# Down-projection order: three sets of lag between product groups, with slot assignment, weight forms and load steps refitted

A Trainium2 kernel in raw Bass, reviewed for correctness before it was run.

## The reference

~~~python
import jax, jax.numpy as jnp
from jax import lax
import numpy as np
D_MODEL = 1024
BATCH = 1
SEQ = 2048
DEPTH = 1
D_MIX = D_MODEL
D_RG = D_MIX // 2
D_ML = D_MIX - D_RG
RG_BLOCKS = 8
RG_BLOCK_DIM = D_RG // RG_BLOCKS
RG_C = 8.0
ML_HEADS = 4
ML_HEAD_DIM = D_ML // ML_HEADS
ML_CHUNK = 64
CONV_WIDTH = 4
D_FF = 4 * D_MODEL
EPS = 1e-6
SPLIT_SIZES = (D_RG, D_RG, D_ML, D_ML, D_ML, D_ML, ML_HEADS, ML_HEADS)
D_IN = sum(SPLIT_SIZES)
kernel_name = "hymba_rglru_mlstm_sandwich_layer"
def rmsnorm(x, g):
    xf = x.astype(jnp.float32)
    y = xf * lax.rsqrt(jnp.mean(xf * xf, axis=-1, keepdims=True) + EPS) * g.astype(jnp.float32)
    return y.astype(x.dtype)
def causal_depthwise_conv(x, w, b):
    c = x.shape[-1]
    y = lax.conv_general_dilated(
        x, w[:, None, :].astype(x.dtype), window_strides=(1,),
        padding=[(CONV_WIDTH - 1, 0)], dimension_numbers=("NWC", "WIO", "NWC"),
        feature_group_count=c)
    return y + b.astype(x.dtype)
def rg_lru(x, gate_r_w, gate_r_b, gate_i_w, gate_i_b, lam):
    bsz, s, _ = x.shape
    xf = x.astype(jnp.float32)
    xb = xf.reshape(bsz, s, RG_BLOCKS, RG_BLOCK_DIM)
    r = jax.nn.sigmoid(jnp.einsum("bsgi,gij->bsgj", xb, gate_r_w.astype(jnp.float32)).reshape(bsz, s, D_RG)
                       + gate_r_b.astype(jnp.float32))
    i = jax.nn.sigmoid(jnp.einsum("bsgi,gij->bsgj", xb, gate_i_w.astype(jnp.float32)).reshape(bsz, s, D_RG)
                       + gate_i_b.astype(jnp.float32))
    log_a = -RG_C * r * jax.nn.softplus(-lam.astype(jnp.float32))
    a = jnp.exp(log_a)
    b_in = jnp.sqrt(-jnp.expm1(2.0 * log_a)) * (i * xf)
    def combine(c1, c2):
        a1, b1 = c1
        a2, b2 = c2
        return a1 * a2, a2 * b1 + b2
    _, h = lax.associative_scan(combine, (a, b_in), axis=1)
    return h
def mlstm_chunkwise(q, k, v, log_i, log_f):
    bsz, s, nh, dh = q.shape
    L = ML_CHUNK
    nc = s // L
    to_chunks = lambda t: t.reshape(bsz, nc, L, nh, dh).transpose(0, 3, 1, 2, 4)
    q = to_chunks(q) * (dh ** -0.5)
    k = to_chunks(k)
    v = to_chunks(v)
    log_i = log_i.reshape(bsz, nc, L, nh).transpose(0, 3, 1, 2)
    log_f = log_f.reshape(bsz, nc, L, nh).transpose(0, 3, 1, 2)
    bcum = jnp.cumsum(log_f, axis=-1)
    b_last = bcum[..., -1]
    w = b_last[..., None] - bcum + log_i
    m_loc = jnp.max(w, axis=-1)
    kw = jnp.exp(w - m_loc[..., None])
    c_loc = jnp.einsum("bhcl,bhcld,bhcle->bhcde", kw, k, v)
    n_loc = jnp.einsum("bhcl,bhcld->bhcd", kw, k)
    def step(carry, inp):
        c_st, n_st, m_st = carry
        c_l, n_l, m_l, bl = inp
        m_new = jnp.maximum(bl + m_st, m_l)
        s_old = jnp.exp(bl + m_st - m_new)
        s_new = jnp.exp(m_l - m_new)
        c_new = s_old[..., None, None] * c_st + s_new[..., None, None] * c_l
        n_new = s_old[..., None] * n_st + s_new[..., None] * n_l
        return (c_new, n_new, m_new), (c_st, n_st, m_st)
    init = (jnp.zeros((bsz, nh, dh, dh), jnp.float32),
            jnp.zeros((bsz, nh, dh), jnp.float32),
            jnp.zeros((bsz, nh), jnp.float32))
    xs = (c_loc.transpose(2, 0, 1, 3, 4), n_loc.transpose(2, 0, 1, 3),
          m_loc.transpose(2, 0, 1), b_last.transpose(2, 0, 1))
    _, (c_prev, n_prev, m_prev) = lax.scan(step, init, xs)
    c_prev = c_prev.transpose(1, 2, 0, 3, 4)
    n_prev = n_prev.transpose(1, 2, 0, 3)
    m_prev = m_prev.transpose(1, 2, 0)
    d_mat = bcum[..., :, None] - bcum[..., None, :] + log_i[..., None, :]
    causal = jnp.tril(jnp.ones((L, L), dtype=bool))
    d_mat = jnp.where(causal, d_mat, -jnp.inf)
    inter_log = bcum + m_prev[..., None]
    m_s = jnp.maximum(inter_log, jnp.max(d_mat, axis=-1))
    p = jnp.exp(d_mat - m_s[..., None])
    scores = jnp.einsum("bhcsd,bhcjd->bhcsj", q, k) * p
    inter_w = jnp.exp(inter_log - m_s)
    num = (jnp.einsum("bhcsj,bhcje->bhcse", scores, v)
           + inter_w[..., None] * jnp.einsum("bhcsd,bhcde->bhcse", q, c_prev))
    den = jnp.sum(scores, axis=-1) + inter_w * jnp.einsum("bhcsd,bhcd->bhcs", q, n_prev)
    h = num / jnp.maximum(jnp.abs(den), jnp.exp(-m_s))[..., None]
    return h.transpose(0, 2, 3, 1, 4).reshape(bsz, s, nh, dh)
def hybrid_mixer(u, w_in, rg_conv_w, rg_conv_b, rg_gate_r_w, rg_gate_r_b, rg_gate_i_w, rg_gate_i_b,
                 rg_lambda, ml_conv_w, ml_conv_b, ml_igate_b, ml_fgate_b, rg_out_gain, ml_out_gain, w_out):
    bsz, s, _ = u.shape
    proj = jnp.einsum("bsd,de->bse", u, w_in.astype(u.dtype))
    idx = np.cumsum(SPLIT_SIZES)[:-1].tolist()
    rg_x, rg_gate, ml_q, ml_k, ml_v, ml_o, ml_i, ml_f = jnp.split(proj, idx, axis=-1)
    rg_xc = causal_depthwise_conv(rg_x, rg_conv_w, rg_conv_b)
    h_rg = rg_lru(rg_xc, rg_gate_r_w, rg_gate_r_b, rg_gate_i_w, rg_gate_i_b, rg_lambda)
    y_rg = rmsnorm(h_rg * jax.nn.gelu(rg_gate.astype(jnp.float32)), rg_out_gain)
    qk = jax.nn.silu(causal_depthwise_conv(jnp.concatenate([ml_q, ml_k], axis=-1), ml_conv_w, ml_conv_b))
    q, k = jnp.split(qk.astype(jnp.float32), 2, axis=-1)
    hd = (bsz, s, ML_HEADS, ML_HEAD_DIM)
    log_i = ml_i.astype(jnp.float32) + ml_igate_b.astype(jnp.float32)
    log_f = jax.nn.log_sigmoid(ml_f.astype(jnp.float32) + ml_fgate_b.astype(jnp.float32))
    h_ml = mlstm_chunkwise(q.reshape(hd), k.reshape(hd), ml_v.astype(jnp.float32).reshape(hd), log_i, log_f)
    h_ml = jax.nn.sigmoid(ml_o.astype(jnp.float32)).reshape(hd) * h_ml
    y_ml = rmsnorm(h_ml, ml_out_gain.reshape(ML_HEADS, ML_HEAD_DIM)).reshape(bsz, s, D_ML)
    y = jnp.concatenate([y_rg, y_ml], axis=-1).astype(u.dtype)
    return jnp.einsum("bse,ed->bsd", y, w_out.astype(u.dtype))
def setup_inputs(seed: int = 0) -> dict:
    key = jax.random.key(seed)
    ks = jax.random.split(key, 24)
    f32 = jnp.float32
    nrm = lambda k, shape, scale: jax.random.normal(k, shape, f32) * scale
    gain = lambda k, shape: 1.0 + 0.02 * jax.random.normal(k, shape, f32)
    u = jax.random.uniform(ks[9], (DEPTH, D_RG), f32, 0.9, 0.999)
    p = u ** (1.0 / RG_C)
    rg_lambda = jnp.log(p) - jnp.log1p(-p)
    ml_fgate_b = jnp.linspace(3.0, 6.0, ML_HEADS, dtype=f32)[None, :] + nrm(ks[13], (DEPTH, ML_HEADS), 0.1)
    return {
        "x": jax.random.normal(ks[0], (BATCH, SEQ, D_MODEL), f32),
        "pre_mix_gain": gain(ks[1], (DEPTH, D_MODEL)),
        "w_in": nrm(ks[2], (DEPTH, D_MODEL, D_IN), D_MODEL ** -0.5),
        "rg_conv_w": nrm(ks[3], (DEPTH, CONV_WIDTH, D_RG), CONV_WIDTH ** -0.5),
        "rg_conv_b": nrm(ks[4], (DEPTH, D_RG), 0.02),
        "rg_gate_r_w": nrm(ks[5], (DEPTH, RG_BLOCKS, RG_BLOCK_DIM, RG_BLOCK_DIM), RG_BLOCK_DIM ** -0.5),
        "rg_gate_r_b": nrm(ks[6], (DEPTH, D_RG), 0.02),
        "rg_gate_i_w": nrm(ks[7], (DEPTH, RG_BLOCKS, RG_BLOCK_DIM, RG_BLOCK_DIM), RG_BLOCK_DIM ** -0.5),
        "rg_gate_i_b": nrm(ks[8], (DEPTH, D_RG), 0.02),
        "rg_lambda": rg_lambda,
        "ml_conv_w": nrm(ks[10], (DEPTH, CONV_WIDTH, 2 * D_ML), CONV_WIDTH ** -0.5),
        "ml_conv_b": nrm(ks[11], (DEPTH, 2 * D_ML), 0.02),
        "ml_igate_b": nrm(ks[12], (DEPTH, ML_HEADS), 0.1),
        "ml_fgate_b": ml_fgate_b,
        "rg_out_gain": gain(ks[14], (DEPTH, D_RG)),
        "ml_out_gain": gain(ks[15], (DEPTH, D_ML)),
        "w_out": nrm(ks[16], (DEPTH, D_MIX, D_MODEL), D_MIX ** -0.5),
        "post_mix_gain": gain(ks[17], (DEPTH, D_MODEL)),
        "pre_mlp_gain": gain(ks[18], (DEPTH, D_MODEL)),
        "mlp_w_up": nrm(ks[19], (DEPTH, D_MODEL, D_FF), D_MODEL ** -0.5),
        "mlp_w_down": nrm(ks[20], (DEPTH, D_FF, D_MODEL), D_FF ** -0.5),
        "post_mlp_gain": gain(ks[21], (DEPTH, D_MODEL)),
    }
def reference(x, pre_mix_gain, w_in, rg_conv_w, rg_conv_b, rg_gate_r_w, rg_gate_r_b, rg_gate_i_w,
              rg_gate_i_b, rg_lambda, ml_conv_w, ml_conv_b, ml_igate_b, ml_fgate_b, rg_out_gain,
              ml_out_gain, w_out, post_mix_gain, pre_mlp_gain, mlp_w_up, mlp_w_down, post_mlp_gain):
    h = x
    for l in range(DEPTH):
        u = rmsnorm(h, pre_mix_gain[l])
        mix = hybrid_mixer(u, w_in[l], rg_conv_w[l], rg_conv_b[l], rg_gate_r_w[l], rg_gate_r_b[l],
                           rg_gate_i_w[l], rg_gate_i_b[l], rg_lambda[l], ml_conv_w[l], ml_conv_b[l],
                           ml_igate_b[l], ml_fgate_b[l], rg_out_gain[l], ml_out_gain[l], w_out[l])
        h = h + rmsnorm(mix, post_mix_gain[l])
        v = rmsnorm(h, pre_mlp_gain[l])
        ff = jnp.square(jax.nn.relu(jnp.einsum("bsd,df->bsf", v, mlp_w_up[l].astype(v.dtype))))
        ff = jnp.einsum("bsf,fd->bsd", ff, mlp_w_down[l].astype(v.dtype))
        h = h + rmsnorm(ff, post_mlp_gain[l])
    return h
_drawn_inputs = setup_inputs
def setup_inputs(seed=0):
    import zlib
    import numpy as np
    out = dict(_drawn_inputs(seed))
    spreads = {}
    factors = {'rg_gate_r_b': 8.0,
     'rg_gate_i_b': 8.0,
     'ml_conv_b': 6.159,
     'ml_igate_b': 200.0,
     'rg_out_gain': 94.843,
     'ml_out_gain': 83.651,
     'post_mix_gain': 10.297,
     'pre_mlp_gain': 41.835,
     'post_mlp_gain': 55.589}
    for name, (base, spread) in spreads.items():
        noise = np.random.default_rng([zlib.crc32(name.encode()), seed]).standard_normal(out[name].shape)
        drawn = base * np.exp(spread * noise) if base else spread * noise
        out[name] = __import__('jax').numpy.asarray(drawn.astype(out[name].dtype))
    for name, factor in factors.items():
        out[name] = (out[name] * factor).astype(out[name].dtype)
    return out
~~~

## The kernel before

This version passed the check below.

Parts that the change does not touch are left out, as marked.

~~~python
import math
from contextlib import ExitStack
import concourse.bass as bass
from concourse import mybir
F32 = mybir.dt.float32
F32R = mybir.dt.float32r
ALU = mybir.AluOpType
ACT = mybir.ActivationFunctionType
ds = bass.ds
P = 128
D = 1024
SEQ = 2048
KT = D // P
NG = 4
CHUNK = 128
TILE = 512
NT = SEQ // TILE
CPT = TILE // CHUNK
NC = SEQ // CHUNK
STEPS = NG * NT
DFF = 4096
EPS = 1e-6
HD = 128
BIG = 1.0e30
SQRT_2_PI = math.sqrt(2.0 / math.pi)
LOG_SQRT_EPS = 0.5 * math.log(EPS)
EXP_CAP = 43.0
UNITS = ("q", "k", "v", "x", "o", "g")
W_COL = {"x": 0, "g": 512, "q": 1024, "k": 1536, "v": 2048, "o": 2560, "if": 3072}
K_ML_CONV, K_RG_CONV, K_QB, K_KB, K_XB, K_RB, K_IB, K_LAM, K_RG_GAIN, K_ML_GAIN, K_PRE_MLP, K_PRE_MIX = (
    0, 8, 12, 13, 14, 15, 16, 17, 18, 19, 20, 22)
PAR_ROWS = 96
RB = NG * CPT
LOG1P_TERMS = 8
class Sems:
    def __init__(self, nc, k, prefix, names, credit, going_on=None):
        self.base = STEPS if going_on else 0
        self.credit = credit + self.base
        self.by_name = dict(zip(names, going_on)) if going_on else {n: new_semaphore(nc, k, prefix + n) for n in names}
# ... lines 40 to 67 left out
def build_mixers(nc, a, k, block):
    with ExitStack() as ctx:
        def sb(name, shape, dt=F32):
            return ctx.enter_context(nc.sbuf_tensor("m_" + name, shape, dt))
        def sem(name):
            return new_semaphore(nc, k, "m_" + name)
# ... lines 74 to 78 left out
        with ExitStack() as first:
            x_first = [first.enter_context(nc.sbuf_tensor(f"m_x_first{i}", [P, D], F32)) for i in range(CPT)]
# ... lines 81 to 91 left out
        with ExitStack() as second:
            x_second = [second.enter_context(nc.sbuf_tensor(f"m_x_second{i}", [P, D], F32)) for i in range(CPT)]
# ... lines 94 to 132 left out
        with ExitStack() as whole:
            k["ps"] = whole.enter_context(nc.psum_tensor("o_ps", [P, 8, 512], F32))
        unit_ps = [ctx.enter_context(nc.psum_tensor(f"m_unit_ps{b}", [P, TILE], F32)) for b in range(3)]
        bank3, bank4, s_ps = (ctx.enter_context(nc.psum_tensor("m_" + n, [P, 512], F32))
                              for n in ("bank3", "bank4", "s_ps"))
        nd_ps = ctx.enter_context(nc.psum_tensor("m_nd_ps", [P, 2, 512], F32))
# ... lines 139 to 143 left out
        PE_S = "mm_q mm_k mm_v mm_x mm_o mm_g gate_mm tr_k tr_v tr_o s_mm st_mm num_mm ss_mm tr_y"
        ACT_S = ("xq xk xv xx xo xg so sq sk r ii ktok vtok g2 gt av th a2 iw s_old kw pm sb ysq on2 den2 rms yrg_hi yml_hi")
        DVE_S = ("front hist cq ck cx q_silu k_silu ix t1 bin hc h gu0 gu gg yrg0 yrg ss parg0 parg kw_arg qiw vkw sp "
# ... lines 147 to 183 left out
        U_PARTS = ((0, 3), (3, 6), (6, KT))
# ... lines 185 to 858 left out
        def _(dve):
# ... lines 860 to 871 left out
            def convolve(u, p, g):
                n = "qkx".index(u)
                ready("x" + u, p)
                ready("front", p)
# ... lines 876 to 898 left out
            def decay_arguments(m):
# ... lines 900 to 907 left out
                ready("parg0", m)
                nc.vector.tensor_tensor(p_t[:], p_t[:], k["mask"][:].unsqueeze(1).broadcast_to([P, CPT, P]), ALU.min).then_inc(s["parg"], 1)
            def silus(m):
                ready("sq", m)
# ... lines 912 to 979 left out
            def head_total(m):
                ready("den2", m)
                if isinstance(m, int):
                    dve.wait_ge(floor_made, min(m + 1, NT))
                nc.vector.tensor_tensor(den2[:], den2[:], k["floor"][:, ds(m * CPT, CPT)], ALU.max
                                        ).then_inc(s["dmax"], 1)
                dve.wait_ge(s["on2"], m * CPT + CPT + 1)
# ... lines 987 to 1001 left out
            def split_low(u, g):
                c = UNITS.index(u)
                dve.wait_ge(w_split[u], g * 2 + 3)
                nc.vector.tensor_tensor(w_lo[u][:], w_raw[c % 3][:], w_hi[u][:].bitcast(F32), ALU.subtract
# ... lines 1006 to 1028 left out
            def gate_absolute(p):
# ... lines 1030 to 1035 left out
                nc.vector.scalar_tensor_tensor(out=r_abs[:], in0=lf_row, scalar=-1.0, in1=lf_row,
                                               op0=ALU.mult, op1=ALU.max).then_inc(abs_made, 1)
            def gate_log1p(p):
                nonlocal count
                dve.wait_ge(z_made, p + 1)
                count = fold_log1p(nc, dve, own, count, r_z[:], r_s[:], r_t[:], r_abs[:])
            def chunk_locals(p):
                link(nc.vector.scalar_tensor_tensor(out=lf_row, in0=lf_row, scalar=0.0, in1=r_abs[:],
                                                    op0=ALU.min, op1=ALU.subtract))
                link(nc.vector.tensor_tensor_scan(b_row[:], ones_row[:], lf_row, 0.0, ALU.mult, ALU.add))
                link(nc.vector.tensor_tensor_scan(mloc_row[:], lf_row, li_row, -BIG, ALU.add, ALU.max))
                nc.vector.tensor_tensor(cv_row[:], li_row, b_row[:], ALU.subtract).then_inc(locals_made, 1)
            def chunk_maxima(p):
                dve.wait_ge(ends_tr, p + 1)
                link(nc.vector.tensor_copy(ends[:].rearrange("a h g c -> a (h g c)"), ends_ps))
                for g in range(NG):
                    link(nc.vector.tensor_tensor_scan(m_end[:, g, :], ends[:, 0, g, :], ends[:, 1, g, :],
                                                      m_carry[:, g:g + 1], ALU.add, ALU.max))
                link(nc.vector.tensor_copy(m_prev[:, :, 0], m_carry[:]))
                link(nc.vector.tensor_copy(m_carry[:], m_end[:, :, CPT - 1]))
                nc.vector.tensor_copy(m_prev[:, :, 1:CPT], m_end[:, :, 0:CPT - 1]).then_inc(prev_made, 1)
            def chunk_rows(p):
# ... lines 1058 to 1060 left out
                link(nc.vector.scalar_tensor_tensor(out=m_row[:], in0=b_row[:], scalar=m_prev_col[:], in1=mloc_row[:],
                                                    op0=ALU.add, op1=ALU.max))
                link(nc.vector.tensor_tensor(e1_row[:], b_row[:], m_row[:], ALU.subtract))
                link(nc.vector.tensor_scalar(e2_row[:], e1_row[:], m_prev_col[:], None, ALU.add))
                link(nc.vector.tensor_scalar(e3_row[:], m_row[:], -1.0, LOG_SQRT_EPS, ALU.mult, ALU.add))
                nc.vector.tensor_scalar(e3_row[:], e3_row[:], EXP_CAP, None, ALU.min).then_inc(rows_made, 1)
            def decay_rates():
                nonlocal count
                lam = k["par"][:, K_LAM * NG:(K_LAM + 1) * NG]
                dve.wait_ge(lam_act, 1)
                count = fold_log1p(nc, dve, own, count, lam_z[:], lam_s[:], lam_t[:], lam_o[:])
                link(nc.vector.tensor_scalar(lam_s[:], lam, -1.0, 0.0, ALU.mult, ALU.max))
                link(nc.vector.tensor_tensor(lam_s[:], lam_s[:], lam_o[:], ALU.add))
                link(nc.vector.tensor_scalar(k["rate"][:], lam_s[:], 8.0, None, ALU.mult))
# ... lines 1075 to 1209 left out
            lam_col = k["par"][:, K_LAM * NG:(K_LAM + 1) * NG]
            nc.vector.scalar_tensor_tensor(out=lam_abs[:], in0=lam_col, scalar=-1.0, in1=lam_col, op0=ALU.mult, op1=ALU.max
                                           ).then_inc(lam_dve, 1)
            dve.wait_ge(const_made, 8)
            first_period()
            gated_period(1, None, False)
            gated_period(2, 0, False)
            gated_period(3, 0, True)
            with dve.Fori(1, NG) as g:
                for t in range(NT):
                    p = g * NT + t
                    period(p, g, g + (-1 if t < 1 else 0), True, before=g + (-1 if t < 2 else 0), split=(t == NT - 1),
                           late=g + -1 if t == 0 else None)
            period(STEPS, NG, NG - 1, False, before=(STEPS - 2) // NT, late=NG - 1)
            head_low(STEPS - 1, NG - 1)
        k["pe_sems"] = [s[n] for n in PE_S.split()]
        k["act_sems"] = [s[n] for n in ACT_S.split()]
        k["dve_sems"] = [s[n] for n in DVE_S.split()]
        k["y_in"], k["y_in_base"] = u_out, 32 * len(U_PARTS) * 2
        k["xh_in"], k["xh_in_base"] = u_in, 32 * (STEPS - NT) // 2
        k["v_out"], k["v_out_base"] = [yrg_out, yml_out], 32 * (STEPS + 1)
        k["v_back"], k["v_back_base"] = [wif_in, bias_in], [32, 48]
        k["gains_in"], k["gains_in_base"] = par_in, 16 * 11
        k["w_split"] = [w_split[u] for u in UNITS] + [const_made, ident_made]
        k["w_split_base"] = [NG * 2] * 6 + [6, 0]
        k["fin_out"] = raw_first + k["x_in"] + [k["gates_out"]]
        k["fin_out_base"] = [32] * 3 + [32] * 4 + [16 * (NT - 1)]
        k["post_mlp_in"], k["post_mlp_in_base"] = rows_in, 16 * STEPS
        k["mixer_done"] = (s["yml_lo"], s.ready(STEPS - 1))
        k["y_stored"] = ((yrg_out, 32 * (STEPS + 1)), (yml_out, 32 * (STEPS + 1)))
class Tally:
    def __init__(self, sem, start):
        self.sem, self.start = sem, start
    def at(self, n):
        return self.sem, n + self.start
PRODUCTS = (("a11", "b11", 0, True), ("s3", "t3", 1, True), ("s2", "t2", 0, False), ("a22", "t4", 1, False),
            ("s1", "t1", 0, False), ("a12", "b21", 2, True), ("s4", "b22", 0, False))
FIRST_SET = (0, 5, 1, 2, 3, 4, 6)
EVERY_SET = tuple(range(7))
DOWN = {"a11": ("b11", 0, True, ("11",)), "s1": ("t1", 1, True, ("22",)), "s3": ("t3", 2, True, ("22",)),
        "s2": ("t2", 0, False, ("12", "21", "22")), "a12": ("b21", 3, True, ("11",)),
        "s4": ("b22", 1, False, ("12",)), "a22": ("t4", 2, False, ("21",))}
class DownOrder:
    USES = 4 * 8
    def __init__(self):
        sets = [[(p, s - 2 * DOWN[p][1]) for p in DOWN if 0 <= s - 2 * DOWN[p][1] < self.USES]
                for s in range(self.USES + 6)]
        placed = sorted((max(s, 1), list(DOWN).index(p) if s < 2 else 0, s, n, (p, u))
                        for s, products in enumerate(sets) for n, (p, u) in enumerate(products))
        self.products = [x[-1] for x in placed]
        self.set_of = [x[2] for x in placed]
        self.index = {pu: m for m, pu in enumerate(self.products)}
        other = {("a11", 1): "s3", ("s2", 1): "a22", ("a12", self.USES - 2): "a11", ("a12", self.USES - 1): "s2"}
        self.slot = [other.get(pu, pu[0]) for pu in self.products]
        self.loads, self.freed, seen = [], [], {}
        for m, slot in enumerate(self.slot):
            self.freed.append(seen[slot][-1] if slot in seen else None)
            seen.setdefault(slot, []).append(m)
            self.loads.append(len(seen[slot]))
        self.high_at, self.low_at = [], []
        for m in range(len(self.products)):
            free = -1 if self.freed[m] is None else self.freed[m]
            self.high_at.append(-1 if m < 4 else max(free, 0, self.high_at[-1]))
            self.low_at.append(-1 if m < 4 else max(min(self.high_at[m] + 2, m - 3), self.low_at[-1]))
        self.added, n = [], 0
        for p, u in self.products:
            n += len(DOWN[p][3])
            self.added.append(n)
        self.forms = [("a11", 0), ("s2", 0), ("s1", 0)]
        self.form_high_at, self.form_low_at = dict.fromkeys(self.forms, -1), dict.fromkeys(self.forms, -1)
        rest = [(3, ("s4", 0)), (9, ("s3", 0)), (12, ("a22", 0)), (20, ("a12", 0))]
        rest += [(self.index[p, 8 * c - 1] + 4, (p, c)) for c in range(1, 4) for p in DOWN]
        for at, form in sorted(rest):
            self.forms.append(form)
            self.form_low_at[form], self.form_high_at[form] = at, at - 1
        self.tiles = sorted((self.index["a12" if half else "a22", 24 + j], j, half) for j in range(8) for half in range(2))
    def at_step(self, when, m):
        return [n for n, x in enumerate(when) if x == m]
    def forms_at(self, when, m):
        return [f for f in self.forms if when[f] == m]
def build_output(nc, a, k, out, block):
    NB = 2
    TB = NC // NB
    HALVES = 2
    PAIRS = DFF // (2 * P)
    SETS = NB * PAIRS
    order = DownOrder()
    STEPS_DOWN, CHUNKS = len(order.products), 4
    with ExitStack() as ctx:
        base = k["u_at"]
        def at(kb, name, shape, dt=F32):
            return nc.alloc_sbuf_tensor_at("o_" + name, shape, dt, offset=base + int(kb * 1024))
        def sem(name):
            return new_semaphore(nc, k, "o_" + name)
        ctx.enter_context(nc.sbuf_tensor("o_arena", [P, 154 * 256], F32))
        y_hi, y_lo, xh, post_mix, pre_mlp = (k["o_" + n] for n in ("y_hi", "y_lo", "xh", "post_mix", "pre_mlp"))
        w_hi = [t[:].rearrange("p k f -> p (k f)") for t in k["w_hi"]] + [t[:] for t in k["w67_hi"]]
        w_lo = [t[:].rearrange("p k f -> p (k f)") for t in k["w_lo"]] + [t[:] for t in k["w67_lo"]]
        raw_a, raw_b = at(0, "raw_a", [P, 2, 4, 512]), at(32, "raw_b", [P, 2, 4, 512])
        t2_raw = at(124, "t2_raw", [P, 4, 512])
        vb_hi, vb_lo = at(16, "vb_hi", [P, 2, 4, 512], F32R), at(48, "vb_lo", [P, 2, 4, 512], F32R)
        b22_hi, b22_lo = at(80, "b22_hi", [P, 4, 512], F32R), at(88, "b22_lo", [P, 4, 512], F32R)
        def halves_of(tile):
            return [tile[:, 0:2], tile[:, 2:4]]
        def in_w(n):
            return [[t[2 * n + q].rearrange("p (k t) -> p k t", t=512) for q in range(2)] for t in (w_hi, w_lo)]
        form = {"b11": [halves_of(vb_hi[:, 0]), halves_of(vb_lo[:, 0])],
                "b21": [halves_of(vb_hi[:, 1]), halves_of(vb_lo[:, 1])],
                "b22": [halves_of(b22_hi[:]), halves_of(b22_lo[:])],
                "t3": in_w(0), "t2": in_w(1), "t4": in_w(2), "t1": in_w(3)}
        first_raw = {"b11": raw_a[:, 0], "t1": raw_a[:, 0], "t3": raw_a[:, 1], "b21": raw_b[:, 0], "t4": raw_b[:, 0],
                     "b22": raw_b[:, 1], "t2": t2_raw[:]}
        form2 = {"b11": [halves_of(at(32, "b11_hi2", [P, 4, 512], F32R)), halves_of(at(0, "b11_lo2", [P, 4, 512], F32R))],
                 "t3": [halves_of(at(40, "t3_hi2", [P, 4, 512], F32R)), halves_of(at(96, "t3_lo2", [P, 4, 512], F32R))]}
        form2 |= {PRODUCTS[n][1]: form[PRODUCTS[n - 2][1]] for n in range(2, 7)}
        slab, slab_sum = at(32, "slab", [P, 4, 512]), at(40, "slab_sum", [P, 4, 512])
        w_at = {"a11": 132, "a12": 136, "s3": 64, "s2": 68, "a22": 72, "s1": 76, "s4": 104}
        slot_hi = {n: at(w_at[n], n + "_hi", [P, 4, P], F32R) for n in w_at}
        slot_lo = {n: at(w_at[n] + 2, n + "_lo", [P, 4, P], F32R) for n in w_at}
        up_raw = [at(116 + 8 * b, f"up_raw{b}", [P, KT, 2 * P]) for b in range(2)]
        sums = {n: at(140 + 2 * i, n + "_sum", [P, 4, P]) for i, n in enumerate(("s3", "s1", "s2", "s4"))}
        block_at = {"c11": (8, 108), "c22": (10, 110), "c21": (12, 112), "c12": (14, 14), "s1": (150, 150),
                    "s2": (152, 152), "s4": (114, 114)}
        stage = {n: [at(kb[b], f"stage_{n}_{b}", [P, 512]) for b in range(2)] for n, kb in block_at.items()}
        h1_t = [at(96 + 4 * b, f"h1_t{b}", [P, D]) for b in range(2)]
# ... lines 1335 to 1339 left out
        acc = [[at(kb, f"acc{u}{half}", [P, D]) for half, kb in enumerate(pair)] for u, pair in enumerate(acc_at)]
        down_form = {"a11": form["b21"], "s2": form["b22"], "a12": form["b11"], "s1": form["t3"], "s4": form["t2"], "s3": form["t4"],
                     "a22": form["t1"]}
        landing = {"a11": at(56, "d_b11", [P, 4, 512]), "a12": at(48, "d_b21", [P, 4, 512]),
                   "s4": nc.alloc_sbuf_tensor_at("o_d_b22", [P, 4, 512], F32, offset=k["w_at"] + 8 * 4096)}
        down_raw = {p: halves_of(landing[p]) if p in landing else [lo.bitcast(F32) for lo in down_form[p][1]]
                    for p in down_form}
# ... lines 1347 to 1349 left out
        last_junk = at(140, "last_junk", [P, D])
        late_tiles = {NC - 2: "s1", NC - 1: "s4"}
        late_h1 = {i: at(w_at[slot], f"late_h1_{i}", [P, D]) for i, slot in late_tiles.items()}
        ps = k["ps"]
# ... lines 1354 to 1376 left out
        post_mlp_in = Tally(k["post_mlp_in"], k["post_mlp_in_base"])
        ff_in = {n: Tally(x, b) for n, x, b in zip(DOWN, y_in + xh_in + [t.sem for t in v_out] + [gains_in], (
            [y0 + TB // 2 * 32] * 2 + [xh0 + TB * 16] * 2 + [v_out[0].start + TB // 2 * 16] * 2 + [gains0 + 32]))}
        w_in = {"a11": late_in[0], "s2": late_in[1], "s1": later_in[0], "s4": later_in[1],
                "s3": Tally(form_in[0].sem, form_in[0].start + 4 * 32), "a22": Tally(form_in[1].sem, form_in[1].start + 3 * 32),
                "a12": Tally(up_in[0].sem, up_in[0].start + PAIRS * 16)}
        h1_out, rg_scale = [sem(f"h1_out{b}") for b in range(2)], sem("rg_scale")
        out_tiles = out[0].rearrange("(n p) d -> p n d", p=P)
# ... lines 1385 to 1391 left out
        sums_down = {"t1": k["wt_d"][:, 1, :, half_1], "t3": k["wt_d"][:, 1, :, half_2],
                     "t4": k["wt_d"][:, 0, :, half_1], "t2": k["wt_d"][:, 0, :, half_2]}
        ff_block = {"a11": "c22", "a12": "c12", "a22": "c11", "s1": "s1", "s2": "s2", "s3": "c21", "s4": "s4"}
        def order_of(S):
            return FIRST_SET if isinstance(S, int) and S == 0 else EVERY_SET
        def place(S, product):
            return order_of(S).index(product)
        def of_pair(b, name):
            f, d = int(name[1]) - 1, int(name[2]) - 1
# ... lines 1401 to 1426 left out
        def acc_of(p, u):
            return [acc[u % 8][2 - int(ij[0])][:, (int(ij[1]) - 1) * 512:int(ij[1]) * 512] for ij in DOWN[p][3]]
        def tile_of(u, half):
            return u // 4 * TB + half * 4 + u % 4
        @block.sync
        def _(sp):
# ... lines 1433 to 1446 left out
            def load_up(pair, b):
                sp.dma_start(up_raw[b][:], up[:, :, ds(pair * (2 * P), 2 * P)]).then_inc(up_in[b].sem, 16)
            def store_ff(S, b, B, part=tuple(DOWN)):
                sp.wait_ge(*squared.at((S + 1) * 4))
                sp.wait_ge(*ff_sum_made.at((S + 1) * 4))
                for p in part:
                    i = list(DOWN).index(p)
                    src = stage[ff_block[p]][b][:].rearrange("p (j o t) -> p j o t", o=1, t=P)
                    sp.dma_start(k["ff_d"][i, B][:, :, ds(S - PAIRS * B, 1), :], src).then_inc(ff_out[b].sem, 16)
# ... lines 1456 to 1463 left out
            def load_ff(m):
                p, u = order.products[m]
                if u == 24 and p == "a11":
                    for b in range(2):
                        sp.wait_ge(*ff_out[b].at(PAIRS * 7 * 16))
                if order.freed[m] is not None:
                    sp.wait_ge(*dn_mm.at(order.freed[m] + 1))
                slot, j = order.slot[m], u % 8
                src = k["ff_d"][list(DOWN).index(p), j // 4][:, j % 4, u // 8 * 4:u // 8 * 4 + 4, :]
                sp.dma_start(slot_lo[slot][:].bitcast(F32), src).then_inc(ff_in[slot].sem, 16)
            def load_down(p, c):
                name = DOWN[p][0]
                if c:
                    sp.wait_ge(*dn_mm.at(order.index[p, 8 * c - 1] + 1))
                if name[0] == "t":
                    sp.wait_ge(*slab_out.at(64 * (c + 2)))
# ... lines 1480 to 1482 left out
            def up_set(j, b, B):
                S = j * 2 + b
# ... lines 1485 to 1497 left out
                    load_form(1)
                if is_set(S, PAIRS - 1):
                    load_form(2)
                if not is_set(S, 0) and not is_set(S, SETS - 1):
                    store_ff(S - 1, 1 - b, 0 if is_set(S, PAIRS) else B)
                if is_set(S, PAIRS - 1):
                    for i in range(3, 7):
                        load_form(i)
                if is_set(S, PAIRS):
                    load_down("a11", 0)
                if is_set(S, PAIRS + 1):
                    load_down("s2", 0)
                if is_set(S, SETS - 1):
                    for p in range(2):
                        sp.wait_ge(*ff_out[p].at((PAIRS - 2) * 7 * 16))
                    for m in range(4):
                        sp.wait_ge(*up_mm.at(S * 7 + m + 1))
                        load_ff(m)
                    load_down("s1", 0)
                    store_ff(S - 1, 1 - b, B)
                    sp.wait_ge(*up_mm.at(SETS * 7))
            def down_step(m):
                for n in order.at_step(order.high_at, m):
                    load_ff(n)
                for p, c in order.forms:
                    if c and order.index[p, 8 * c - 1] == m:
                        load_down(p, c)
            load_up(0, 0)
            load_y(TB)
            load_y(TB + 1)
            for n in range(NC):
                if n + 2 < NC:
                    if n >= TB:
                        load_y(n + 2)
                    load_x(n + 2)
                if n > TB:
                    park_out(n - 1)
            sp.wait_ge(*form_lo_made.at(8))
            load_up(1, 1)
            set_loops(sp, up_set)
            for m in range(STEPS_DOWN):
                down_step(m)
                if m in (0, 4, 7, 14):
                    load_down({0: "s4", 4: "s3", 7: "a22", 14: "a12"}[m], 0)
                if 9 <= m <= 12:
                    store_ff(SETS - 1, 1, 1, tuple(DOWN)[2 * (m - 9):2 * (m - 8)])
                if m == 17:
                    for b in range(2):
                        sp.wait_ge(*ff_out[b].at(PAIRS * 7 * 16))
                    sp.dma_start(post_mlp[:], a["post_mlp_gain"][0].partition_broadcast(P)).then_inc(post_mlp_in.sem, 16)
                for i in late_tiles:
                    slot = late_tiles[i]
                    if m == order.index[slot, 31]:
                        _, j, half = order.tiles[i]
                        T = tile_of(j, half)
                        sp.wait_ge(*dn_mm.at(m + 1))
                        for b in range(2):
                            sp.wait_ge(h1_out[b], 16 * TB)
                        sp.dma_start(late_h1[i][:], out_tiles[:, T:T + 1, :]).then_inc(ff_in[slot].sem, 16)
            for i in late_tiles:
                _, j, half = order.tiles[i]
                T = tile_of(j, half)
                sp.wait_ge(s["fm"], s.ready(i))
                sp.dma_start(out_tiles[:, T:T + 1, :], acc[j][half][:]).then_inc(post_mlp_in.sem, 16)
            sp.wait_ge(*post_mlp_in.at(16 * (1 + len(late_tiles))))
        @block.gpsimd
        def _(pool):
            def add_final(i):
                _, j, half = order.tiles[i]
                T = tile_of(j, half)
                pool.wait_ge(s["fm"], s.ready(i))
                pool.dma_start(out_tiles[:, T:T + 1, :], acc[j][half][:], accum_op=ALU.add).then_inc(fin_out.sem, 16)
            def weight_sums(i, c, kt, rows, n):
                pool.dma_start(rows[:], w_down[:, :, 4 * c + kt, :]).then_inc(slab_in.sem, 16)
                pool.wait_ge(*slab_in.at(16 * (i + 1)))
                b11, b12, b21, b22 = rows[:, 1, half_1], rows[:, 1, half_2], rows[:, 0, half_1], rows[:, 0, half_2]
                pool.tensor_tensor(b11, b12, b11, ALU.subtract).then_inc(t_made.sem, 1)
                pool.wait_ge(*t_made.at(n + 1))
                pool.tensor_tensor(b12, b22, b12, ALU.subtract).then_inc(t_made.sem, 1)
                pool.wait_ge(*t_made.at(n + 2))
                pool.tensor_tensor(b22, b22, b11, ALU.subtract).then_inc(t_made.sem, 1)
                pool.wait_ge(*t_made.at(n + 3))
                pool.tensor_tensor(b21, b21, b22, ALU.subtract).then_inc(t_made.sem, 1)
                pool.wait_ge(*t_made.at(n + 4))
                pool.dma_start(k["wt_d"][:, :, 4 * c + kt, :], rows[:]).then_inc(slab_out.sem, 16)
            def form_sums(b11, b12, b21, b22, t1, t3, t2, t4, n):
                pool.tensor_tensor(t1, b12, b11, ALU.subtract).then_inc(t_made.sem, 1)
                pool.wait_ge(*t_made.at(n + 1))
                pool.tensor_tensor(t3, b22, b12, ALU.subtract).then_inc(t_made.sem, 1)
# ... lines 1587 to 1602 left out
            for kt in range(4):
                pool.wait_ge(*slab_out.at(16 * min(4 + kt, 6)))
                weight_sums(4 + kt, 0, kt, w_sum[kt % 2], 24 + 4 * kt)
            pool.wait_ge(*slot_lo_made.at(SETS * 7))
# ... lines 1607 to 1617 left out
        def _(pe):
# ... lines 1619 to 1654 left out
            def up_set(j, b, B):
                S = j * 2 + b
                for n, p in enumerate(order_of(S)):
                    w, v, bank, begins = PRODUCTS[p]
                    if is_set(S, 0) and w in ("s3", "s4"):
                        transposes(NC - 2 if w == "s3" else NC - 1)
                    pe.wait_ge(*slot_lo_made.at(S * 7 + (n + 1)))
                    if is_set(S, 0):
# ... lines 1663 to 1665 left out
                    if n == 0:
# ... lines 1667 to 1670 left out
                        else:
                            pe.wait_ge(*squared.at((S - 1) * 4))
                    if is_set(S, 0) and w == "a12":
                        pe.wait_ge(s["mix"], s.ready(NC - 1))
                    if w in ("s2", "a22", "s1"):
                        pe.wait_ge(*snap.at(S * 3 + ("s2", "a22", "s1").index(w) + 1))
                    if w == "s4":
                        pe.wait_ge(*joined.at(S * 3 + 2))
                    dst = ps[:, set_banks[b][bank], :]
# ... lines 1680 to 1682 left out
            def down_product(m):
                (p, u), sd = order.products[m], order.set_of[m]
                name, group, begins, into = DOWN[p]
                pe.wait_ge(*ff_lo_made.at(m + 1))
                if u % 8 == 0:
                    pe.wait_ge(*down_lo_made.at(2 * (order.forms.index((p, u // 8)) + 1)))
                if m == 0:
                    pe.wait_ge(*squared.at((SETS - 1) * 4))
                if sd == 3:
                    pe.wait_ge(*squared.at(SETS * 4))
                first = {0: "a11", 1: "s1", 2: "s3", 3: "a12"}[group]
                final = {0: "s2", 1: "s4", 2: "a22", 3: "a12"}[group]
                if not begins:
                    pe.wait_ge(*added.at(order.added[order.index[first, u]]))
                elif u >= 2:
                    pe.wait_ge(*added.at(order.added[order.index[final, u - 2]]))
                dst = ps[:, down_banks[sd % 2][group], :]
                (m_hi, m_lo), s_hi, s_lo = down_form[p], slot_hi[order.slot[m]], slot_lo[order.slot[m]]
# ... lines 1701 to 1717 left out
        def _(act):
# ... lines 1719 to 1750 left out
            def first_form(n, q):
# ... lines 1752 to 1758 left out
                if name[0] == "t":
                    act.wait_ge(*t_made.at(("t1", "t3", "t2", "t4").index(name) * 2 + (q + 1)))
                if n == 6:
                    ready("v", NC - 1)
# ... lines 1763 to 1770 left out
            def high_of_slot(S, j, b, n):
# ... lines 1772 to 1775 left out
                else:
                    act.wait_ge(*sum_made.at(S * 4 + (tuple(sums).index(name) + 1)))
                    src = sums[name][:]
                nc.scalar.activation(slot_hi[name][:], src, ACT.Copy).then_inc(slot_hi_made.sem, 1)
# ... lines 1780 to 1826 left out
            def up_set(j, b, B):
                S = j * 2 + b
# ... lines 1829 to 1852 left out
                if is_set(S, PAIRS + 1):
                    down_high("a11", 0)
                if is_set(S, SETS - 2):
                    down_high("s2", 0)
                if ahead:
                    second_form(1)
# ... lines 1859 to 1933 left out
            def down_step(m):
                for n in order.at_step(order.high_at, m):
                    ff_high(n)
                if m == 3:
# ... lines 1938 to 1958 left out
        def _(dve):
# ... lines 1960 to 2013 left out
            def slot_sum(S, j, b, n):
                a11, a12, a21, a22 = (of_pair(b, x) for x in ("a11", "a12", "a21", "a22"))
                name, x, y, op = (("s3", a11, a21, ALU.subtract), ("s1", a21, a22, ALU.add),
                                  ("s2", sums["s1"][:], a11, ALU.subtract), ("s4", a12, sums["s2"][:], ALU.subtract))[n]
                if n == 0:
                    if not is_set(S, 0):
# ... lines 2020 to 2043 left out
            def ff_sum(S, j, b, n):
                c11, c12, c21, c22 = (stage[x][b][:] for x in ("c11", "c12", "c21", "c22"))
                s1, s2, s4 = (stage[x][b][:] for x in ("s1", "s2", "s4"))
                dst, x, y, op = ((s1, c21, c11, ALU.add), (s2, s1, c22, ALU.subtract), (c21, c22, c21, ALU.subtract),
                                 (s4, c12, s2, ALU.subtract))[n]
                if n == 0:
                    dve.wait_ge(*squared.at(S * 4 + 3))
# ... lines 2051 to 2060 left out
            def down_low(p, c):
                hi, lo = down_form[p]
                count = 2 * order.forms.index((p, c))
                for q in range(2):
                    dve.wait_ge(*down_hi_made.at(count + q + 1))
# ... lines 2066 to 2072 left out
            def up_set(j, b, B):
                S = j * 2 + b
# ... lines 2075 to 2102 left out
                if is_set(S, PAIRS + 1):
                    down_low("a11", 0)
                if is_set(S, SETS - 2):
                    down_low("s2", 0)
                if ahead:
                    second_form(1)
# ... lines 2109 to 2177 left out
            def final(i):
# ... lines 2179 to 2185 left out
                if i in late_tiles:
                    scaled.then_inc(late_scaled, 1)
                    dve.wait_ge(late_scaled, i - (NC - len(late_tiles)) + 1 + after_mixers)
                    dve.wait_ge(*ff_in[late_tiles[i]].at(16 * (order.loads[order.index[late_tiles[i], 31]] + 1)))
                    nc.vector.tensor_tensor(acc[j][half][:], acc[j][half][:], late_h1[i][:], ALU.add).then_inc(s["fm"], 1)
                else:
# ... lines 2192 to 2230 left out
def new_semaphore(nc, k, name):
    return k["sems"].enter_context(nc.semaphore(name))
def hybrid_layer(nc, a, out):
    with ExitStack() as ctx:
        def sb(name, shape, dt=F32):
            return ctx.enter_context(nc.sbuf_tensor(name, shape, dt))
# ... lines 2237 to 2241 left out
        with ExitStack() as early:
            k["early"] = {n: early.enter_context(nc.sbuf_tensor("m_" + n, shape, dt)) for n, shape, dt in (
# ... lines 2244 to 2252 left out
        for name, n in (("raw_in_p", 3), ("raw_in_m", 3), ("raw_in_o", 2)):
            k[name] = [ctx.enter_context(nc.semaphore(f"{name}{i}")) for i in range(n)]
        mixer_consts = ctx.enter_context(ExitStack())
        def sb(name, shape, dt=F32):
            return mixer_consts.enter_context(nc.sbuf_tensor(name, shape, dt))
        k["u_at"] = nc.sbuf_base
        k |= {"u_hi": sb("u_hi", [P, 2, KT, TILE], F32R), "u_lo": sb("u_lo", [P, 2, KT, TILE], F32R)}
        with ExitStack() as later:
            for n in ("y_hi", "y_lo"):
                k["o_" + n] = [later.enter_context(nc.sbuf_tensor(f"o_{n}{b}", [P, KT, P], F32R)) for b in range(2)]
            k["o_post_mix"], k["o_pre_mlp"] = (later.enter_context(nc.sbuf_tensor("o_" + n, [P, D], F32))
                                               for n in ("post_mix", "pre_mlp"))
            k["o_xh"] = [later.enter_context(nc.sbuf_tensor(f"o_xh{b}", [P, D], F32)) for b in range(2)]
        k |= {
# ... lines 2267 to 2275 left out
            "x_in": [ctx.enter_context(nc.semaphore(f"x_in{i}")) for i in range(CPT)],
            "gates_out": ctx.enter_context(nc.semaphore("gates_out")),
            "gates_in": ctx.enter_context(nc.semaphore("gates_in")),
            "gate_w_in": ctx.enter_context(nc.semaphore("gate_w_in")),
# ... lines 2280 to 2284 left out
        k["uhi_d"] = nc.dram_tensor("uhi_d", [P, KT, SEQ], F32).ap()
        k["ulo_d"] = nc.dram_tensor("ulo_d", [P, KT, SEQ], F32).ap()
        k["gates_d"] = nc.dram_tensor("gates_d", [NT, 4 * NG, TILE], F32).ap()
        k["rows_d"] = nc.dram_tensor("rows_d", [2, NG * SEQ], F32).ap()
        k["yhi_d"] = nc.dram_tensor("yhi_d", [P, KT, SEQ], F32).ap()
        k["ylo_d"] = nc.dram_tensor("ylo_d", [P, KT, SEQ], F32).ap()
        k["v_d"] = nc.dram_tensor("v_d", [P, 2, KT, 512], F32).ap()
        k["t_d"] = nc.dram_tensor("t_d", [P, 4, 4, 512], F32).ap()
        k["ff_d"] = nc.dram_tensor("ff_d", [7, 2, P, 4, DFF // (2 * P), P], F32).ap()
        k["wt_d"] = nc.dram_tensor("wt_d", [P, 2, DFF // (2 * P), D], F32).ap()
# ... lines 2295 to 2298 left out
        k["w67_split"] = new_semaphore(nc, k, "w67_split")
# ... lines 2300 to 2303 left out
_INS = ["x", "pre_mix_gain", "w_in", "rg_conv_w", "rg_conv_b", "rg_gate_r_w", "rg_gate_r_b", "rg_gate_i_w",
        "rg_gate_i_b", "rg_lambda", "ml_conv_w", "ml_conv_b", "ml_igate_b", "ml_fgate_b", "rg_out_gain",
        "ml_out_gain", "w_out", "post_mix_gain", "pre_mlp_gain", "mlp_w_up", "mlp_w_down", "post_mlp_gain"]
_OUT = (1, SEQ, D)
def kernel(**inputs):
# ... lines 2309 to 2313 left out
    a = {n: nc.dram_tensor("in_" + n, arrays["in_" + n].shape, F32, kind="ExternalInput").ap() for n in _INS}
    out = nc.dram_tensor("out_0", _OUT, F32, kind="ExternalOutput").ap()
# ... lines 2316 to 2318 left out
~~~

## The change

The second MLP matmul runs as seven Strassen-Winograd products in four PSUM groups, and each group starts a fixed number of sets after the one before. The change lengthens that lag from two sets to three, so the weights of the later groups have more time to load and split after the up-projection. Short sets at the start and end borrow idle operand slots so that loads still run ahead of the matmuls. The a12 weights and the last gain vector are loaded later, to match their later first use.

~~~diff
--- before.py
+++ after.py
@@ -1251,16 +1251,17 @@
         "s4": ("b22", 1, False, ("12",)), "a22": ("t4", 2, False, ("21",))}
 class DownOrder:
     USES = 4 * 8
     def __init__(self):
-        sets = [[(p, s - 2 * DOWN[p][1]) for p in DOWN if 0 <= s - 2 * DOWN[p][1] < self.USES]
-                for s in range(self.USES + 6)]
+        sets = [[(p, s - 3 * DOWN[p][1]) for p in DOWN if 0 <= s - 3 * DOWN[p][1] < self.USES]
+                for s in range(self.USES + 9)]
         placed = sorted((max(s, 1), list(DOWN).index(p) if s < 2 else 0, s, n, (p, u))
                         for s, products in enumerate(sets) for n, (p, u) in enumerate(products))
         self.products = [x[-1] for x in placed]
         self.set_of = [x[2] for x in placed]
         self.index = {pu: m for m, pu in enumerate(self.products)}
-        other = {("a11", 1): "s3", ("s2", 1): "a22", ("a12", self.USES - 2): "a11", ("a12", self.USES - 1): "s2"}
+        other = {("a11", 1): "s3", ("s2", 1): "a22", ("a12", self.USES - 3): "s3", ("a12", self.USES - 2): "a11", ("a12", self.USES - 1): "s2"}
+        other |= {("a11", 2): "s4", ("s2", 2): "a12"}
         self.slot = [other.get(pu, pu[0]) for pu in self.products]
         self.loads, self.freed, seen = [], [], {}
         for m, slot in enumerate(self.slot):
             self.freed.append(seen[slot][-1] if slot in seen else None)
@@ -1269,17 +1270,17 @@
         self.high_at, self.low_at = [], []
         for m in range(len(self.products)):
             free = -1 if self.freed[m] is None else self.freed[m]
             self.high_at.append(-1 if m < 4 else max(free, 0, self.high_at[-1]))
-            self.low_at.append(-1 if m < 4 else max(min(self.high_at[m] + 2, m - 3), self.low_at[-1]))
+            self.low_at.append(-1 if m < 4 else max(min(self.high_at[m] + 2, m - 3), self.high_at[m], self.low_at[-1]))
         self.added, n = [], 0
         for p, u in self.products:
             n += len(DOWN[p][3])
             self.added.append(n)
         self.forms = [("a11", 0), ("s2", 0), ("s1", 0)]
         self.form_high_at, self.form_low_at = dict.fromkeys(self.forms, -1), dict.fromkeys(self.forms, -1)
-        rest = [(3, ("s4", 0)), (9, ("s3", 0)), (12, ("a22", 0)), (20, ("a12", 0))]
-        rest += [(self.index[p, 8 * c - 1] + 4, (p, c)) for c in range(1, 4) for p in DOWN]
+        rest = [(3, ("s4", 0)), (9, ("s3", 0)), (12, ("a22", 0)), (24, ("a12", 0))]
+        rest += [(min(self.index[p, 8 * c - 1] + 4, self.index[p, 8 * c] - 2), (p, c)) for c in range(1, 4) for p in DOWN]
         for at, form in sorted(rest):
             self.forms.append(form)
             self.form_low_at[form], self.form_high_at[form] = at, at - 1
         self.tiles = sorted((self.index["a12" if half else "a22", 24 + j], j, half) for j in range(8) for half in range(2))
@@ -1536,13 +1537,13 @@
             load_up(1, 1)
             set_loops(sp, up_set)
             for m in range(STEPS_DOWN):
                 down_step(m)
-                if m in (0, 4, 7, 14):
-                    load_down({0: "s4", 4: "s3", 7: "a22", 14: "a12"}[m], 0)
+                if m in (0, 4, 7, 18):
+                    load_down({0: "s4", 4: "s3", 7: "a22", 18: "a12"}[m], 0)
                 if 9 <= m <= 12:
                     store_ff(SETS - 1, 1, 1, tuple(DOWN)[2 * (m - 9):2 * (m - 8)])
-                if m == 17:
+                if m == 20:
                     for b in range(2):
                         sp.wait_ge(*ff_out[b].at(PAIRS * 7 * 16))
                     sp.dma_start(post_mlp[:], a["post_mlp_gain"][0].partition_broadcast(P)).then_inc(post_mlp_in.sem, 16)
                 for i in late_tiles:
~~~

## The check

The check is the build for the chip, then a run in the instruction-level simulator with its race detector on. The run must end, and the outputs must be finite and agree with the reference within bounds. The ways it can end:

A. it passes
B. a data race: two accesses to the same memory (SBUF, PSUM or DRAM) that nothing orders, a PSUM bank conflict among them
C. a semaphore race: a wait that different increments can meet, or an increment or clear that is not ordered with a wait and can change what the wait sees
D. deadlock or hang: instructions wait on each other for ever, whether the build finds the cycle, the simulator stops, or the run times out
E. NaN or inf turns up in an output or on the way
F. wrong values: finite, but they differ from the reference by more than the check allows
G. a read of memory that was never written or still holds another tile's data, or an access out of bounds
H. the build refuses the kernel: no space, an operand or instruction that the hardware rules do not allow, or a check of the builder such as low-precision accumulation
I. the chip stops the program with an error

## The review, before the run

**Order, recomputed.** Products 0–3 are still a11 0, a11 1, s2 0, s2 1. Set 2 is now only a11 2 (m4) and s2 2 (m5). Sets 3–5 have four products (m6–17), sets 6–8 have six (m18–35), and sets 9–31 have seven (m36–196). Then come three sets of five, three of three, and three single a12 products (m221–223). The sum is 224, so `range(self.USES + 9)` drops nothing.

**Slots.** m4 takes slot s4 and m5 takes slot a12. Neither has a `freed` entry. `high_at` is 0 for both, and sync has already passed `sp.wait_ge(*up_mm.at(SETS * 7))`, so the up matmuls are done with them. s4 0 (m9) reloads slot s4 after `dn_mm` of m4. a12 0 (m40) reloads slot a12 after m5. m0–m3 keep the slots that the four `up_mm` waits in the last up set release.

At the end, a12 29 borrows s3 (last used at m218), a12 30 a11 and a12 31 s2. `late_h1` uses s1 and s4, whose last products are m207 and m210, so nothing collides. Its wait comes from `order.loads`, which counts the extra s4 load. Safe.

**High and low steps.** Early values: m8 high 2, low 4; m9 high 4, low 6; m10 high 6, low 7. In the three-product sets, m215 has high 212 and low 212. m221 has 218 and 218. Low is never before high, both are monotone, and both stay at least three steps ahead of their product. That tightest spacing also existed with lag two.

**PSUM.** A bank is chosen by `sd % 2` and group, and u and u−2 still share it. The waits on `added` name `(first, u)` and `(final, u - 2)`, so a lag of three does not break them. Sets below 3 now touch only group 0, a subset of before. Product 5 waits for the add of product 4, a distance of one. The only low half in the vector engine's step 4 is `ff_low(8)`, loaded after product 2, so no cycle forms through it.

`if sd == 3` now falls at m6 instead of m8. The last squares must therefore be issued on ScalarE before anything that needs product 6. The `if m == 3:` branch fits that, but its body is not shown.

**Weight forms.** First uses are s4 m9, s3 m20, a22 m23 and a12 m40. Their low steps are 3, 9, 12 and 24, and the loads are issued at 0, 4, 7 and 18. Chunk 1 of a11 loads at step 24, is split at 27/28 and used at 30. The new `min` matters for a12 chunk 3: it loads at 199, low is at 202, use is at 204. Counts go through `order.forms.index`, so they follow the new order.

**Accumulators.** Group 3 now lags nine sets, more than the eight accumulators. a11 u+8 therefore adds into block 11 before a12 u does. Only the summation order changes, and the two adds are about eleven products apart. The first writer of each block is still a11 or s2 with u < 8. `order.tiles` still ends with a12 30 and a12 31. A hidden wait that named a12 u−8 ahead of a11 u would now hang. Nothing shown does that.

**Least trusted place.** First writes to accumulators come earlier: u=4 at m10 (was 12), u=5 at m14 (was 18), u=6 at m18 (was 24), u=7 at m24 (was 31). The arena is tight, so some accumulators probably lie over the last set's `stage` buffers, which sync stores at steps 9–12.

Sync's `ff_out` wait moved from 17 to 20. Through `ff_low(27)` it orders the vector engine only from step 23, so u=6 would need its own `ff_out` wait. Such a wait cannot hang at m14 or later: the stores need only product 12. At m10 it could, because product 12 (s2 4) waits for the add of m10. `acc_at` and the add code are not shown. The redundant `ff_out` wait in `load_ff` suggests this code guards each consumer explicitly.

**Numerics.** The products and the hi/lo splitting are unchanged.

A 0.61, B 0.16, C 0.02, D 0.13, E 0.01, F 0.03, G 0.02, H 0.01, I 0.01

Forecast: A

## The result

The version passed the check. It also gave the right result on a Trainium2 chip.

## An earlier try

An earlier version of this change deadlocked:

~~~text
DeadlockException: Deadlock detected!
simulate(): machine quiescent with 29 timeline(s) still parked — deadlock:
  core 0 I-12794: parked on SemWait { wait: SyncWait { sync_type: semaphore, id: 177, ant_name: Some("m_ss"), wait_mode: sem_ge_imm, wait_value: Some(239), wait_reg: None }, receive_overhead_ns: 12 }
  core 0 I-14503: parked on SemWait { wait: SyncWait { sync_type: semaphore, id: 168, ant_name: Some("m_t1"), wait_mode: sem_ge_imm, wait_value: Some(28), wait_reg: None }, receive_overhead_ns: 8 }
  core 0 I-14505: parked on DeviceAcquire { device: Engine { engine: Activation, component: WAIT_STAGE }, role: OTHER, parts: DeviceParts { mask: 65535, mode: 0 } }
  core 0 I-14507: parked on DeviceAcquire { device: Engine { engine: Activation, component: WAIT_STAGE }, role: OTHER, parts: DeviceParts { mask: 65535, mode: 0 } }
  core 0 I-14509: parked on DeviceAcquire { device: Engine { engine: Activation, component: WAIT_STAGE }, role: OTHER, parts: DeviceParts { mask: 65535, mode: 0 } }
  core 0 I-14511: parked on DeviceAcquire { device: Engine { engine: Activation, component: WAIT_STAGE }, role: OTHER, parts: DeviceParts { mask: 65535, mode: 0 } }
[cut]
~~~

From that version to this one:

~~~diff
--- before.py
+++ after.py
@@ -1253,31 +1253,31 @@
     USES = 4 * 8
     def __init__(self):
         sets = [[(p, s - 3 * DOWN[p][1]) for p in DOWN if 0 <= s - 3 * DOWN[p][1] < self.USES]
                 for s in range(self.USES + 9)]
         placed = sorted((max(s, 1), list(DOWN).index(p) if s < 2 else 0, s, n, (p, u))
                         for s, products in enumerate(sets) for n, (p, u) in enumerate(products))
         self.products = [x[-1] for x in placed]
         self.set_of = [x[2] for x in placed]
         self.index = {pu: m for m, pu in enumerate(self.products)}
-        other = {("a11", 1): "s3", ("s2", 1): "a22", ("a12", self.USES - 2): "a11", ("a12", self.USES - 1): "s2"}
+        other = {("a11", 1): "s3", ("s2", 1): "a22", ("a12", self.USES - 3): "s3", ("a12", self.USES - 2): "a11", ("a12", self.USES - 1): "s2"}
         other |= {("a11", 2): "s4", ("s2", 2): "a12"}
         self.slot = [other.get(pu, pu[0]) for pu in self.products]
         self.loads, self.freed, seen = [], [], {}
         for m, slot in enumerate(self.slot):
             self.freed.append(seen[slot][-1] if slot in seen else None)
             seen.setdefault(slot, []).append(m)
             self.loads.append(len(seen[slot]))
         self.high_at, self.low_at = [], []
         for m in range(len(self.products)):
             free = -1 if self.freed[m] is None else self.freed[m]
             self.high_at.append(-1 if m < 4 else max(free, 0, self.high_at[-1]))
-            self.low_at.append(-1 if m < 4 else max(min(self.high_at[m] + 2, m - 3), self.low_at[-1]))
+            self.low_at.append(-1 if m < 4 else max(min(self.high_at[m] + 2, m - 3), self.high_at[m], self.low_at[-1]))
         self.added, n = [], 0
         for p, u in self.products:
             n += len(DOWN[p][3])
             self.added.append(n)
         self.forms = [("a11", 0), ("s2", 0), ("s1", 0)]
         self.form_high_at, self.form_low_at = dict.fromkeys(self.forms, -1), dict.fromkeys(self.forms, -1)
         rest = [(3, ("s4", 0)), (9, ("s3", 0)), (12, ("a22", 0)), (24, ("a12", 0))]
         rest += [(min(self.index[p, 8 * c - 1] + 4, self.index[p, 8 * c] - 2), (p, c)) for c in range(1, 4) for p in DOWN]
         for at, form in sorted(rest):
~~~

## Which parts matter

Each of these was run through the same check:

- the change without its part at lines 1255 to 1256 (from `sets = [[(p, s - 2 * DOWN[p][1]) for p in DOWN if 0 <= s - 2 * DOWN[p]`) of the kernel before: passed the check
- the change without its part at lines 1262 to 1262 (from `other = {("a11", 1): "s3", ("s2", 1): "a22", ("a12", self.USES - 2): "`) of the kernel before: passed the check
- the change without its part at lines 1273 to 1273 (from `self.low_at.append(-1 if m < 4 else max(min(self.high_at[m] + 2, m - 3`) of the kernel before: passed the check

## Why

Where the earlier try failed, the version holds because VectorE never forms the low half of a down-product operand at a step before the one where ScalarE forms its high half. From m4 on, each product's load and high half sit at step `high_at[m]`: sync's `load_ff(n)` waits for `dn_mm` of the slot's last product, and ScalarE then runs `for n in order.at_step(order.high_at, m):` / `ff_high(n)`. The low half, at `low_at[m]`, needs that high half.

The tail is where this nearly fails. With a lag of three, sets 35 to 37 hold three products each (m212 to m220). Three lone a12 products follow: a12 29 at m221, a12 30 at m222 and a12 31 at m223. If a12 29 keeps its own slot, that slot is freed by a12 28 at m219, only two products earlier. So `high_at[221]` is 219. The old formula gives `low_at[221]` = max(min(221, 218), 217) = 218, which is before the high half.

The earlier try stood exactly there. It already had the start slots (`("a11", 2): "s4", ("s2", 2): "a12"`) and the new form steps. It lacked `("a12", self.USES - 3): "s3"` and the `self.high_at[m]` term. No other product had low before high: elsewhere a slot's uses are at least three products apart, and the high step 219 carried over from m221 is no later than `m - 3` for m222 and m223.

In code order, VectorE reaches the low half of m221 in its step 218. ScalarE makes the high half of m221 in its step 219, after all of its own step 218. VectorE therefore waits on a later step of ScalarE. This alone need not hang: the printed waits of product 219 are for adds up to a12 26 (m213) and for a low half made at step 216, and the products just ahead of it need adds no later than s3 30 (m215). If VectorE makes those adds before the low half of m221, the slot can be freed by the printed waits. The cycle closes if ScalarE, before step 219, waits for something VectorE does after that low half.

The dump fits. It shows a wait on `m_t1` at 28, a semaphore listed in `DVE_S`, and instructions queued for `engine: Activation, component: WAIT_STAGE`. The lines that would name the two ends are left out.

There are two repairs, and either one is enough for m221:

- Slot `s3` was last used by s3 31 at m218. With it, high and low both fall at 218 even under the old formula. The run without the `low_at` part passed.
- The clamp to `self.high_at[m]` puts both at 219 when a12 29 stays in its own slot. The run without the `other` part passed. That run also lacked the two start slots, so the check does not need them while the clamp is in; by the old formula m6 would have high 4 and low 3 there. There m6 becomes high 4, low 4, and m8 high 5, low 5.

The run with the lag put back to two passed too, so the later a12 load at 18, its form at 24 and the gain load at 20 also suit the old order.

The printed PSUM waits between down products do not depend on the lag. `order.added[order.index[first, u]]` and `order.added[order.index[final, u - 2]]` name products, not distances, and the bank parity `sd % 2` repeats every two sets of one group.

The accumulators' earlier first writes over memory that may hold the last `stage` data raised no race. What orders them lies in left-out lines.

The evidence does not settle the missing edge of the deadlock. Lag three without the `min` on the form step, or with the a12 load at 14, the form at 20 or the gain load at 17, is not run. No timing is shown.

## On a chip

The version gave the right result on a Trainium2 chip, though nothing shown says over how many runs. By the Trainium skill's page "PSUM — Partial Sum Buffer", two engines on one bank and quadrant at once raise an error and a colliding read mostly returns wrong data, so the `added` waits matter on the chip too.

## The review in hindsight

The forecast was right. The deciding step was the recomputed tail: "m215 has high 212 and low 212. m221 has 218 and 218. Low is never before high". That is the very product where the earlier try went wrong, and the numbers are correct for this version.

A real gap is that the review did not say why those numbers come out. It read the `s3` slot for a12 29 only as a collision question, and did not mention the new `self.high_at[m]` term at all. Taking the two edits out by hand would have given high 219 and low 218 for m221. That shows the place both edits protect, and that one of them would do.

The review put least trust in the accumulators lying over the `stage` buffers, and gave B and D 0.29 together. Much of that rested on left-out code, and the runs found nothing there. Its remark that a12 of one chunk now adds after a11 of the next was correct and harmless within the bounds.

## What to carry to other kernels

When a lag in a software pipeline changes, recompute the reuse distance of every operand slot in the short sets at the start and the end, where fewer products separate two uses. For each stage pair on different engines, check that the consumer's step is never before the producer's. A look-ahead such as `m - 3` needs a floor at the producer's step, or reuse distances that never fall below it. Here either remedy passed, and the try with neither deadlocked.
